# A change to a kernel

A Trainium2 kernel in Tile for eight cores. Each change is traced through the code before it is run; then its result is given, and at the end why.

## The inputs

From the reference program:

~~~python
D_MODEL = 1024
BATCH = 1
SEQ = 512
DEPTH = 2
CHUNK = 64
N_MIXERS = 2
FOX_HEADS = 16
FOX_HEAD_DIM = D_MODEL // FOX_HEADS
FOX_Q_BLOCK = 128
FOX_IN = 3 * D_MODEL + FOX_HEADS
GLA_HEADS = 4
GLA_KEY_DIM = D_MODEL // 2
GLA_VAL_DIM = D_MODEL
GLA_DK = GLA_KEY_DIM // GLA_HEADS
GLA_DV = GLA_VAL_DIM // GLA_HEADS
GLA_GATE_RANK = 16
GLA_GATE_TAU = 16.0
GLA_IN = 2 * GLA_KEY_DIM + GLA_VAL_DIM + GLA_GATE_RANK + GLA_VAL_DIM
D_FF = 4 * D_MODEL
EPS = 1e-6
N_FOX_LAYERS = (DEPTH + 1) // 2
N_GLA_LAYERS = DEPTH // 2
kernel_name = 'fox_gla_hybrid_trunk'
_drawn_inputs = setup_float32
def setup_float32(seed: int = 0) -> dict:
    key = jax.random.key(0)
    ks = jax.random.split(key, 14)
    D = D_MODEL
    nrm = jax.random.normal
    x = nrm(ks[0], (BATCH, SEQ, D), jnp.float32)
    fox_w_in = nrm(ks[1], (N_FOX_LAYERS, D, FOX_IN), jnp.float32) * D ** -0.5
    fox_b_f = jax.random.uniform(ks[2], (N_FOX_LAYERS, FOX_HEADS), jnp.float32, 0.0, 3.0)
    fox_w_out = nrm(ks[3], (N_FOX_LAYERS, D, D), jnp.float32) * D ** -0.5
    gla_w_in = nrm(ks[4], (N_GLA_LAYERS, D, GLA_IN), jnp.float32) * D ** -0.5
    gla_w_gate_up = nrm(ks[5], (N_GLA_LAYERS, GLA_GATE_RANK, GLA_KEY_DIM), jnp.float32) * GLA_GATE_RANK ** -0.5
    gla_b_gate = 0.1 * nrm(ks[6], (N_GLA_LAYERS, GLA_KEY_DIM), jnp.float32)
    gla_norm_g = 1.0 + 0.05 * nrm(ks[7], (N_GLA_LAYERS, GLA_DV), jnp.float32)
    gla_w_out = nrm(ks[8], (N_GLA_LAYERS, GLA_VAL_DIM, D), jnp.float32) * GLA_VAL_DIM ** -0.5
    mlp_w_up = nrm(ks[9], (DEPTH, D, D_FF), jnp.float32) * D ** -0.5
    mlp_w_down = nrm(ks[10], (DEPTH, D_FF, D), jnp.float32) * D_FF ** -0.5
    norm_mix_g = 1.0 + 0.05 * nrm(ks[11], (DEPTH, D), jnp.float32)
    norm_mlp_g = 1.0 + 0.05 * nrm(ks[12], (DEPTH, D), jnp.float32)
    norm_final_g = 1.0 + 0.05 * nrm(ks[13], (D,), jnp.float32)
    return {'x': x, 'fox_w_in': fox_w_in, 'fox_b_f': fox_b_f, 'fox_w_out': fox_w_out,
            'gla_w_in': gla_w_in, 'gla_w_gate_up': gla_w_gate_up, 'gla_b_gate': gla_b_gate,
            'gla_norm_g': gla_norm_g, 'gla_w_out': gla_w_out,
            'mlp_w_up': mlp_w_up, 'mlp_w_down': mlp_w_down,
            'norm_mix_g': norm_mix_g, 'norm_mlp_g': norm_mlp_g, 'norm_final_g': norm_final_g}
def setup_float32(seed=0):
    import zlib
    import numpy as np
    out = dict(_drawn_inputs(seed))
    spreads = {}
    factors = {'gla_b_gate': 2.983, 'gla_norm_g': 3.142}
    for name, (base, spread) in spreads.items():
        noise = np.random.default_rng([zlib.crc32(name.encode()), seed]).standard_normal(out[name].shape)
        drawn = base * np.exp(spread * noise) if base else spread * noise
        out[name] = __import__('jax').numpy.asarray(drawn.astype(out[name].dtype))
    for name, factor in factors.items():
        out[name] = (out[name] * factor).astype(out[name].dtype)
    return out
def setup_inputs():
    return {k: jnp.asarray(v).astype(jnp.bfloat16) for k, v in setup_float32(0).items()}
~~~

## The kernel

This version passes the check below. Parts that the changes do not touch are left out, as marked.

~~~python
import numpy as np
from concourse import mybir
import concourse.bass as bass
AF = mybir.ActivationFunctionType
OP = mybir.AluOpType
AX = mybir.AxisListType
BF = mybir.dt.bfloat16
F32 = mybir.dt.float32
U16 = mybir.dt.uint16
D = 1024
KT = 8
NCH = 4
T = 128
TC = 16
EPS = 1e-6
NEG = -1.0e30
ALL = ("core_a", "core_b", "hbm")
INF = 1e9
BIG = 5.0e34
def input_shard_spec():
    return {
        "fox_b_f": (None, ALL),
# ... lines 23 to 33 left out
    ident = (p == f).astype(np.float32)
# ... lines 35 to 46 left out
class _Op:
    def __init__(self, alts, out, ins, dma=None):
        self.alts, self.out, self.ins, self.dma = alts, out, ins, dma
def _n(ap):
    s = 1
    for v in list(ap.shape)[1:]:
        s *= int(v)
    return s
# ... lines 55 to 74 left out
    def __init__(self, name, eng, psum):
        self.name, self.eng, self.psum = name, eng, psum
# ... lines 77 to 85 left out
    def __init__(self, shape, dt, name, need):
        self.shape, self.dt, self.name, self.need = shape, dt, name, need
class _Wait:
    def __init__(self, flag):
        self.flag = flag
class _Stream:
    def __init__(self, gen, prio):
        self.gen, self.prio, self.item = gen, prio, None
class _Sched:
# ... lines 95 to 97 left out
        self.flags, self.live = set(), []
        self.dma = 0.0
        self.psum, self.names = psum, banknames
        self.banks = {i: 0.0 for i in range(8)}
        self.held = {}
        self.cur = None
    def key(self, ap):
        return ap.tensor.name
# ... lines 106 to 157 left out
    def free(self, *tiles):
        for t in tiles:
            k = t[:].tensor.name
            b = self.held.pop(k)
            self.banks[b] = max(self.used.get(k, {"x": 0.0}).values()) + 0.15
    def do(self, item):
        if isinstance(item, _Wait):
            return None
        if isinstance(item, _Bank):
            b = min(self.banks, key=lambda i: self.banks[i])
            del self.banks[b]
            t = self.psum.tile(item.shape, item.dt, name=item.name, tag=f"b{b}")
# ... lines 170 to 174 left out
        return None
    def spawn(self, gen, prio):
        s = _Stream(gen, prio)
        prev, self.cur = self.cur, s
        try:
            s.item = next(gen)
            self.live.append(s)
        except StopIteration:
            pass
        self.cur = prev
    def run(self):
        while self.live:
            es = [(self.est(s.item), s) for s in self.live]
            m = min(e for e, _ in es)
            assert m < INF, "streams wait for each other"
            s = min((q for q in es if q[0] <= m + 0.01), key=lambda q: q[1].prio)[1]
            self.cur = s
            r = self.do(s.item)
            try:
                s.item = s.gen.send(r)
            except StopIteration:
                self.live.remove(s)
def kernel(tc, ins, outs):
    nc = tc.nc
    ET = mybir.EngineType
    with tc.manual_schedule(engines={ET.PE, ET.Activation, ET.DVE, ET.Pool, ET.SP}):
        _body(tc, nc, ins, outs)
def _body(tc, nc, ins, outs):
    out = outs[0]
    x = ins["x"]
    pe, dve, act, sp, pool = nc.tensor, nc.vector, nc.scalar, nc.sync, nc.gpsimd
    banks = set()
    isps = lambda ap: ap.tensor.name in banks
    P_, V_, A_, G_ = (_Eng(n, e, isps) for n, e in (("pe", pe), ("dve", dve), ("act", act), ("pool", pool)))
    SYNC = mybir.DependencyInfo(mybir.DependencyClass.Sync, mybir.DependencyReason.DATA)
    def copy(o, i):
        op = A_.copy(o, i)
        op.alts += V_.tensor_copy(o, i).alts
        return op
    def copy3(o, i):
        op = copy(o, i)
        op.alts += G_.tensor_copy(o, i).alts
        return op
    def mul(o, i, s):
        op = A_.mul(o, i, s)
        op.alts += V_.tensor_scalar(o, i, s, None, OP.mult).alts
        return op
    class _Either:
        def __getattr__(self, meth):
            def call(*a, **k):
                op = getattr(V_, meth)(*a, **k)
                op.alts += getattr(G_, meth)(*a, **k).alts
                return op
            return call
    E_ = _Either()
    tab = _const_table()
    NTAB = tab.shape[1]
    tab_d = nc.inline_tensor(tab, name="ctab")
    NA = 146
    sb = tc.sbuf_pool(name="sb", bufs=1)
    ps = tc.psum_pool(name="ps", bufs=1)
    with sb as sb, ps as ps:
        sd = _Sched(ps, banks)
        def bank(shape, dt, name, *need):
            return _Bank(shape, dt, name, list(need))
        xs = sb.tile([T, D], BF, name="xs")
        sp.dma_start(out=xs[:], in_=x[0, 0:T, :])
        pid = sp.partition_id()
        act.preload_act_table_set("natural_log_exp_and_others")
        ctab = sb.tile([128, NTAB], U16, name="ctab_sb")
        act.dma_start(out=ctab[:, 0:NA], in_=tab_d[:, 0:NA])
        gl = sb.tile([16, 128], BF, name="gl")
        act.dma_start(out=gl[:], in_=ins["norm_mix_g"].rearrange("l (k p) -> (l k) p", p=128))
        wi = ins["fox_w_in"]
        wfq = [sb.tile([128, KT, 128], BF, name=f"wfq{j}") for j in range(3)]
        wfr = sb.tile([128, KT, 2], BF, name="wfr")
        xo = sb.tile([TC, NCH, D], BF, name="xo")
        def load_fox(j):
            sp.dma_start(out=wfq[j][:], in_=wi[0, :, bass.ds(pid * 128 + j * D, 128)].rearrange("(k p) c -> p k c", p=128))
        load_fox(2)
        sp.dma_start(out=xo[:], in_=x[0].rearrange("(c r t) d -> r t c d", c=NCH, t=TC)[bass.ds(pid, 1), :, :, :].squeeze(0))
        load_fox(0)
        load_fox(1)
        sp.dma_start(out=wfr[:], in_=wi[0, :, bass.ds(pid * 2 + 3 * D, 2)].rearrange("(k p) c -> p k c", p=128))
        bf2 = sb.tile([1, 2], BF, name="bf2")
        sp.dma_start(out=bf2[:], in_=ins["fox_b_f"][:, :])
        sp.dma_start(out=ctab[:, NA:], in_=tab_d[:, NA:])
        glb = sb.tile([25, 128], BF, name="glb")
        sp.dma_start(out=glb[0:16, :], in_=ins["norm_mlp_g"].rearrange("l (k p) -> (l k) p", p=128))
        sp.dma_start(out=glb[16:24, :], in_=ins["norm_final_g"].rearrange("(k p) -> k p", p=128))
        sp.dma_start(out=glb[24:25, :], in_=ins["gla_norm_g"][:, :])
        paced = []
        def load(dst, src, big=True, hold=None):
            n = 2 if len(paced) < 4 else 1
            prev = paced[-n] if big and len(paced) >= n else None
            size = _n(dst) * 2 * 128
            dur = size / 170e3 if _n(dst[:, 0:1]) == 128 else size / 330e3
            def fire():
                d = sp.dma_start(out=dst, in_=src)
                if hold is not None:
                    tc.add_manual_dep(d.ins, hold.res.ins.name, SYNC, reason="first exchanges go ahead of the weights")
                if prev is not None:
                    tc.add_manual_dep(d.ins, prev.res.ins.name, SYNC, reason="pace the weight loads")
                return d
            op = _Op([("sp", fire, 0.4)], dst, [prev.out] if prev else ([hold.out] if hold else []),
                     dma=(0.6, dur if big else 0.2, 1.2))
            if big:
                paced.append(op)
            return op
        wfo = sb.tile([128, D], BF, name="wfo")
        sp.dma_start(out=wfo[:], in_=ins["fox_w_out"][0, :, :])
        wup = [[sb.tile([128, 4, 512], BF, name=f"wup{l}{q}") for q in range(2)] for l in range(2)]
        wdn = [[sb.tile([128, 2, D], BF, name=f"wdn{l}{q}") for q in range(2)] for l in range(2)]
        def load_mlp(l, hold=None):
            u = ins["mlp_w_up"][l, :, :].rearrange("(k p) c -> p k c", p=128)
            d = ins["mlp_w_down"][l, :, :].rearrange("(k p) c -> p k c", p=128)
            for q in range(2):
                yield load(wup[l][q][:], u[:, q * 4:(q + 1) * 4, :], hold=hold)
            for q in range(2):
                yield load(wdn[l][q][:], d[:, q * 2:(q + 1) * 2, :])
            sd.flags.add(("wm", l))
        gi = ins["gla_w_in"]
        headi = pid // 2
        wg = [sb.tile([128, KT, 128], BF, name=f"wg{j}") for j in range(4)]
        wz = sb.tile([128, KT, 16], BF, name="wz")
        gu = sb.tile([16, 128], BF, name="gu")
        gub = sb.tile([1, 128], BF, name="gub")
        wgo = sb.tile([128, D], BF, name="wgo")
        def loads(hold):
            yield from load_mlp(0, hold)
            yield load(wz[:], gi[0, :, 2048:2064].rearrange("(k p) c -> p k c", p=128), False)
            yield load(gu[:], ins["gla_w_gate_up"][0, :, :], False)
            yield load(gub[:], ins["gla_b_gate"][:, :], False)
            sd.flags.add("wz")
            for j, off in [(1, headi * 128 + 512), (0, headi * 128), (3, pid * 128 + 1024), (2, pid * 128 + 2064)]:
                yield load(wg[j][:], gi[0, :, bass.ds(off, 128)].rearrange("(k p) c -> p k c", p=128))
            yield load(wgo[:], ins["gla_w_out"][0, :, :])
            sd.flags.add("wg")
            yield from load_mlp(1)
        F = lambda a: a.bitcast(F32)
        cb16 = lambda o, n: ctab[:, o:o + n].bitcast(BF)
        ident = cb16(0, 128)
        stack = cb16(128, 16)
        nm = sb.tile([128, 2], F32, name="nm")
# ... lines 319 to 321 left out
        pairm = cb16(NA + 256, 128)
        gmask = sb.tile([128, 128], U16, name="gmask")
        rst = sb.tile([128, 128], F32, name="rst")
        onesb = sb.tile([128, 128], BF, name="onesb")
        onesf = sb.tile([128, 128], F32, name="onesf")
        epst = sb.tile([128, 1], F32, name="epst")
        epsg = sb.tile([128, 1], F32, name="epsg")
        wfp = sb.tile([128, KT, 128], BF, name="wfp")
        bfr = sb.tile([1, 128], BF, name="bfr")
        qa = [[sb.tile([128, T], BF, name=f"qa{h}{c}") for c in range(NCH)] for h in range(2)]
        ka = [[sb.tile([128, T], BF, name=f"ka{h}{c}") for c in range(NCH)] for h in range(2)]
        vx = [sb.tile([128, 3, 64], BF, name=f"vx{c}") for c in range(NCH)]
        mz = [sb.tile([128, 128], BF, name=f"mz{c}") for c in range(NCH)]
        at = [sb.tile([128, 128], BF, name=f"at{c}") for c in range(NCH)]
        kz = [sb.tile([128, 2, 128], BF, name=f"kz{c}") for c in range(NCH)]
        fc = [sb.tile([128, T], F32, name=f"fc{c}") for c in range(NCH)]
        gT = sb.tile([128, 16], F32, name="gT")
        gT2 = sb.tile([128, 25], F32, name="gT2")
        fb = sb.tile([128, 2], F32, name="fb")
        gb = sb.tile([128, 1], F32, name="gb")
        wc = sb.tile([128, KT, 128], BF, name="wc")
        wzT = sb.tile([16, KT, 128], BF, name="wzT")
        S = sb.tile([128, 128], F32, name="S")
        sk2 = [sb.tile([128, TC], BF, name=f"sk2{c}") for c in range(NCH)]
        pool.memset(onesb[:], 1.0)
        pool.memset(epst[:], EPS)
        pool.memset(epsg[:], EPS * 128)
        pool.memset(bfr[:], 0.0)
        pool.memset(F(wfp[:]), 0.0)
        pool.memset(onesf[:], 1.0)
        hn0 = sb.tile([128, KT, T], BF, name="hn0")
        hres = [sb.tile([128, KT, TC], F32, name=f"h{c}") for c in range(NCH)]
        PW = 1026
        parts, recvs, mys, alls = {}, {}, {}, {}
        for b in range(4):
            for c in range(NCH):
                recvs[b, c] = recvs[0, c] if b == 3 else sb.tile([128, PW if b == 2 else D], BF, name=f"recv{b}{c}")
        for b in range(5):
            for c in range(0 if b else 1, NCH):
                mys[b, c] = sb.tile([128, KT, TC], BF, name=f"my{b}{c}")
                alls[b, c] = sb.tile([128, KT, 128] if b == 4 else [128, 8, KT, TC], BF, name=f"all{b}{c}")
        so = [t[:] for (b, c), t in recvs.items() if b < 3] + [t[:] for t in alls.values()]
        GCOL = {1: (gT2, 0), 2: (gT, 8), 3: (gT2, 8), 4: (gT2, 16)}
        for c in range(NCH):
            for h, (b, mb) in enumerate(((64, 96), (96, 64))):
                pool.memset(F(qa[h][c][64:128, :]), 0.0)
                pool.memset(F(ka[h][c][64:128, :]), 0.0)
                pool.memset(qa[h][c][b:b + 3, :], 1.0)
# ... lines 370 to 374 left out
        for c in range(NCH):
            pool.memset(F(at[c][:]), 0.0)
            pool.memset(F(kz[c][:]), 0.0)
        def tmp(c, name, shape, dt, tag=None):
            return sb.tile(shape, dt, name=f"{name}_{c}", tag=f"{tag or name}_{c}")
        with tc.collective(replica_groups=[list(range(8))], shared_outs=so, sems=36) as cc:
            sems = list(cc.sems)
            def xchg(dst, src, **kw):
                def fire():
                    s = sems.pop(0)
                    inc = cc.remote_dma_broadcast_einops(dst, src, remote_sem=s, **kw)
                    cc.wait_inc(s, inc, acquire=[dst])
                return _Op([("pool", fire, 0.1)], dst, [src], dma=(0.35, 0.73, 0.2))
            def setup():
                pw = yield bank([128, T], F32, "pw")
                while sd.clk["pe"] < 9.0:
                    yield P_.matmul(pw[:], onesb[:], onesb[:], start=True, stop=True)
                sd.free(pw)
            def gains():
# ... lines 394 to 407 left out
            def gains2():
                pgl = yield bank([128, 25], BF, "pgl2", glb[:])
                yield P_.transpose(pgl[:], glb[:], ident[0:25, 0:25])
                yield V_.tensor_copy(gT2[:], pgl[:])
                sd.free(pgl)
                yield V_.tensor_copy(gmask[:], cb16(NA + 384, 128))
            def own():
                N = NCH * TC
# ... lines 416 to 419 left out
                sq0 = sb.tile([128, KT, N], BF, name="sq0")
                yield A_.activation(sq0[:], px[:], AF.Square)
                hg0 = sb.tile([128, KT, N], F32, name="hg0")
# ... lines 423 to 425 left out
                rs0 = sb.tile([128, N], F32, name="rs0")
# ... lines 427 to 436 left out
                sd.spawn(loads(op), (-9, 0))
                sd.cur.prio = (6, 0)
                for c in range(NCH):
                    yield copy(hres[c][:], px[:, :, c * TC:(c + 1) * TC])
                sd.free(px)
            def gateconst():
                yield _Wait("wz")
                pt = yield bank([16, KT, 128], BF, "pwz", wz[:])
                yield [P_.transpose(pt[:, k, :], wz[:, k, :], ident) for k in range(KT)]
                yield copy(wzT[:], pt[:])
                sd.free(pt)
                for q in range(2):
                    pw = yield bank([128, 4, 128], F32, "pwc", wzT[:])
                    yield [P_.matmul(pw[:, k, :], wzT[:, q * 4 + k, :], gu[:], start=True, stop=True) for k in range(4)]
                    yield copy(wc[:, q * 4:(q + 1) * 4, :], pw[:])
                    sd.free(pw)
                pb = yield bank([128, 1], F32, "pgb", gub[:])
                yield P_.matmul(pb[:], gub[:], onesb[0:1, 0:1], start=True, stop=True)
                yield V_.tensor_copy(gb[:], pb[:])
                sd.free(pb)
                sd.flags.add("gconst")
            def pre():
                a = sb.tile([128, 1], F32, name="ssa")
                b = sb.tile([128, 1], F32, name="ssb")
                sq = tmp(0, "sqa", [128, 512], BF, "ls")
                sv = tmp(0, "sqb", [128, 512], BF, "gmn")
                yield A_.activation(sq[:], xs[:, 0:512], AF.Square, accum_out=a[:])
                yield V_.scalar_tensor_tensor(sv[:], xs[:, 512:1024], 1.0, xs[:, 512:1024], OP.mult, OP.mult, accum_out=b[:])
                yield V_.tensor_tensor(a[:], a[:], b[:], OP.add)
                yield A_.activation(a[:], a[:], AF.Ln, bias=epst[:], scale=1.0 / D)
                yield A_.activation(a[:], a[:], AF.Exp, scale=-0.5)
                px = yield bank([128, KT, T], BF, "px", a[:])
                g4 = lambda k0, k1: V_.tensor_tensor(hn0[:, k0:k1, :], px[:, k0:k1, :],
                                                     gT[:, k0:k1].unsqueeze(2).to_broadcast([128, k1 - k0, T]), OP.mult)
                for q in range(2):
                    qs = slice(q * 512, (q + 1) * 512)
                    yield V_.tensor_scalar(xs[:, qs], xs[:, qs], a[:], None, OP.mult)
                    yield [P_.transpose(px[:, k, :], xs[:, k * 128:(k + 1) * 128], ident) for k in range(q * 4, q * 4 + 4)]
                for k in range(3):
                    yield A_.mul(hn0[:, k, :], px[:, k, :], gT[:, k:k + 1])
                yield g4(3, 8)
                sd.free(px)
                sd.flags.add(("hn", 0))
            def boundary(b, c, stage):
                p0 = sd.cur.prio
                sd.cur.prio = (-1, c)
                w = PW if b == 2 else D
                rv = recvs[b, c]
                yield xchg(rv[:], parts[b, c][:, 0:w], rearrange="R (S t) e -> S (R t) e")
                sk = stack
                if b == 2:
                    pq = yield bank([128, 1], F32, f"pq{c}", rv[:])
                    yield [P_.matmul(pq[:], pairm, rv[:, D + j:D + j + 1], start=(j == 0), stop=(j == 1)) for j in range(2)]
                    l1 = tmp(c, "l1", [128, 1], F32)
                    yield A_.activation(l1[:], pq[:], AF.Ln, bias=epsg[:], scale=1.0 / 256)
                    sd.free(pq)
                    yield A_.activation(l1[:], l1[:], AF.Exp, scale=-0.5)
                    sk = tmp(c, "sk", [128, TC], BF)
                    yield V_.tensor_scalar(sk[:], stack, l1[:], None, OP.mult)
                    sk = sk[:]
                elif b != 0:
                    sk = sk2[c][:]
                pr = yield bank([128, KT, TC], F32, f"pr{b}{c}", rv[:], sk)
                yield [P_.matmul(pr[:, k, :], rv[:, k * 128:(k + 1) * 128], sk, start=True, stop=True) for k in range(KT)]
                h = hres[c]
                yield V_.tensor_tensor(h[:], pr[:], h[:], OP.add)
                sd.free(pr)
                gt, g0 = GCOL[b + 1]
                gain = gt[:, g0:g0 + 8].unsqueeze(2).to_broadcast([128, KT, TC])
                my = mys[b + 1, c]
                if b in (0, 2):
                    yield V_.tensor_tensor(my[:], h[:], gain, OP.mult)
                    sd.spawn(rownorm(c), (stage, c))
                else:
                    sq = tmp(c, "sq", [128, KT, TC], BF)
                    yield V_.tensor_tensor(sq[:], h[:], h[:], OP.mult)
                    hg = tmp(c, "hg", [128, KT, TC], F32)
                    yield E_.tensor_tensor(hg[:], h[:], gain, OP.mult)
                    pss = yield bank([128, TC], F32, f"pss{b}{c}", sq[:])
                    yield [P_.matmul(pss[:], onesb[:], sq[:, k, :], start=(k == 0), stop=(k == KT - 1)) for k in range(KT)]
                    rs = tmp(c, "rs", [128, TC], F32)
                    yield A_.activation(rs[:], pss[:], AF.Ln, bias=epst[:], scale=1.0 / D)
                    sd.free(pss)
                    yield A_.activation(rs[:], rs[:], AF.Exp, scale=-0.5)
                    yield V_.tensor_tensor(my[:], hg[:], rs[:].unsqueeze(1).to_broadcast([128, KT, TC]), OP.mult)
                if b == 3:
                    pf = yield bank([128, 128], BF, f"pf{c}", my[:])
                    yield P_.transpose(pf[:], my[:].rearrange("p k t -> p (k t)"), ident)
                    ft = tmp(c, "ft", [128, 128], BF)
                    yield copy(ft[:], pf[:])
                    sd.free(pf)
                    yield xchg(alls[4, c][:], ft[:].rearrange_multi_partition("(k t) d -> k t d", k=8), repeat="R k t d -> S (R t) k d")
                else:
                    yield xchg(alls[b + 1, c][:], my[:], repeat="R p k t -> S p R k t")
                sd.cur.prio = (stage, c)
            def rownorm(c):
                sq = tmp(c, "sq", [128, KT, TC], BF)
                yield E_.tensor_tensor(sq[:], hres[c][:], hres[c][:], OP.mult)
                pss = yield bank([128, TC], F32, f"prn{c}", sq[:])
                yield [P_.matmul(pss[:], onesb[:], sq[:, k, :], start=(k == 0), stop=(k == KT - 1)) for k in range(KT)]
                rs = tmp(c, "rs", [128, TC], F32)
                yield A_.activation(rs[:], pss[:], AF.Ln, bias=epst[:], scale=1.0 / D)
                sd.free(pss)
                yield A_.activation(rs[:], rs[:], AF.Exp, scale=-1.0)
                yield E_.tensor_tensor(sk2[c][:], rs[:], stack, OP.mult)
            def new_part(b, c):
                if (b, c) not in parts:
                    parts[b, c] = sb.tile([128, PW], BF, name=f"part{b}{c}", tag=f"part{c}")
                return parts[b, c]
            def out_proj(b, c, lhs, w):
                pt = new_part(b, c)
                n = len(lhs)
                for hf in range(2):
                    po = yield bank([128, 512], F32, f"po{b}{c}{hf}", lhs[-1])
                    for f in range(n):
                        yield P_.matmul(po[:], lhs[f], w(f, hf), start=(f == 0), stop=(f == n - 1))
                    sd.spawn(evac(b, c, hf, po), sd.cur.prio)
                yield _Wait(("ev", b, c, 0))
                yield _Wait(("ev", b, c, 1))
            def evac(b, c, hf, po):
                yield copy(parts[b, c][:, hf * 512:(hf + 1) * 512], po[:])
                sd.free(po)
                sd.flags.add(("ev", b, c, hf))
            R = slice(64, 99)
            def fchain(c, pf):
                a = tmp(c, "fa", [128, T], F32, "rr")
                mn = tmp(c, "fmn", [128, T], F32, "bb")
                yield A_.activation(a[R, :], pf[R, :], AF.Abs, bias=fb[R, 0:1])
                yield A_.activation(mn[R, :], pf[R, :], AF.Relu, bias=fb[R, 1:2], scale=-1.0)
                sd.free(pf)
                yield A_.activation(a[R, :], a[R, :], AF.Exp, scale=-1.0)
                yield A_.activation(a[R, :], a[R, :], AF.Ln, bias=1.0)
                yield E_.tensor_tensor(a[R, :], a[R, :], mn[R, :], OP.add)
                if c:
                    yield _Wait(("c", c - 1))
                cn = fc[c]
                yield V_.tensor_tensor_scan(cn[R, :], onesf[R, :], a[R, :],
                                            0.0 if c == 0 else fc[c - 1][R, T - 1:T], OP.mult, OP.add)
                sd.flags.add(("c", c))
                hi = tmp(c, "fhi", [128, T], BF, "km")
                yield copy3(hi[R, :], cn[R, :])
                t1 = tmp(c, "ft1", [128, T], F32, "bc")
                yield V_.scalar_tensor_tensor(t1[R, :], hi[R, :], nm1[R, :], cn[R, :], OP.mult, OP.add)
                mid = tmp(c, "fmid", [128, T], BF, "qm")
                yield copy3(mid[R, :], t1[R, :])
                for h, b in ((0, 64), (1, 96)):
                    r = slice(b, b + 3)
                    yield V_.scalar_tensor_tensor(ka[h][c][r, :], mid[r, :], nm2[r, :], t1[r, :], OP.mult, OP.add)
                sd.flags.add(("f", c))
# ... lines 586 to 603 left out
            def fox(c):
                hn = alls[0, c] if c else hn0
                rhs = (lambda k: hn[:, :, k, :]) if c else (lambda k: hn[:, k, :])
                pr = sd.cur.prio
                yield _Wait(("hn", c))
                for j in (2, 0, 1):
                    pj = yield bank([128, T], F32, f"pj{c}{j}", hn[:], wfq[j][:])
                    yield [P_.matmul(pj[:], wfq[j][:, k, :], rhs(k), start=(k == 0), stop=(k == KT - 1))
                           for k in range(KT)]
                    sd.spawn(qkv(c, j, pj), pr)
                    if j == 2:
                        yield _Wait("fconst")
                        pf = yield bank([128, T], F32, f"pff{c}", hn[:], wfp[:])
                        yield [P_.matmul(pf[:], wfp[:, k, :], rhs(k), start=(k == 0), stop=(k == KT - 1))
                               for k in range(KT)]
                        sd.spawn(fchain(c, pf), (-1, c))
                for j in range(3):
                    yield _Wait(("qkv", c, j))
                yield _Wait(("f", c))
                if c:
                    yield _Wait(("kv", c - 1))
# ... lines 625 to 650 left out
                yield from out_proj(0, c, [oT[:]], lambda f, hf: wfo[:, hf * 512:(hf + 1) * 512])
            def qkv(c, j, pj):
                if j == 2:
                    vT = tmp(c, "vT", [128, T], BF)
                    yield copy(vT[:], pj[:])
                    sd.free(pj)
                    pv = yield bank([128, T], BF, f"pv{c}", vT[:])
                    yield P_.transpose(pv[:], vT[:], ident)
                    yield copy(vx[c][:, 0:3:2, :], pv[:].rearrange("p (h d) -> p h d", h=2))
                    sd.free(pv)
                else:
                    for h in range(2):
                        src = pj[h * 64:(h + 1) * 64, :]
                        yield (mul(qa[h][c][0:64, :], src, 0.125) if j == 0 else copy(ka[h][c][0:64, :], src))
                    sd.free(pj)
                sd.flags.add(("qkv", c, j))
# ... lines 667 to 694 left out
            GT = {}
            def gate(c, pg):
                ls = tmp(c, "ls", [128, 2, T], F32)
                mn = tmp(c, "gmn", [128, 2, T], F32)
                yield A_.activation(ls[:, 0, :], pg[:, 0, :], AF.Abs, bias=gb[:])
                yield V_.tensor_scalar(mn[:, 0, :], pg[:, 0, :], gb[:], 0.0, OP.add, OP.min)
                yield A_.activation(ls[:, 0, :], ls[:, 0, :], AF.Exp, scale=-1.0)
                yield A_.activation(ls[:, 0, :], ls[:, 0, :], AF.Ln, bias=1.0)
                yield E_.tensor_tensor(ls[:, 0, :], mn[:, 0, :], ls[:, 0, :], OP.subtract)
                bb = tmp(c, "bb", [128, 2, 64], F32)
                yield V_.tensor_tensor_scan(bb[:].rearrange("p a b -> p (a b)"), rst[:], ls[:, 0, :], 0.0, OP.mult, OP.add)
                bc = tmp(c, "bc", [128, 2, 64], F32)
                yield V_.tensor_tensor(bc[:], bb[:], bb[:, :, 31:32].to_broadcast([128, 2, 64]), OP.subtract)
                eq = tmp(c, "eq", [128, T], F32)
                ek = tmp(c, "ek", [128, T], F32)
                yield A_.activation(ek[:], bc[:].rearrange("p a b -> p (a b)"), AF.Exp, scale=-1.0 / 16)
                yield A_.activation(eq[:], bc[:].rearrange("p a b -> p (a b)"), AF.Exp, scale=1.0 / 16)
                ee = tmp(c, "ee", [128, 2, 2], F32)
                yield A_.activation(ee[:], bb[:, :, 31:64:32], AF.Exp, scale=1.0 / 16)
                GT[c] = (eq, ek, ee)
                sd.flags.add(("gate", c))
            def silu(c, pg):
                ls = tmp(c, "lr", [128, T], F32)
                sr = tmp(c, "mr2", [128, T], F32, "sr")
# ... lines 719 to 737 left out
            def gla(c):
                hn = alls[2, c]
                pr = sd.cur.prio
                def proj(name, w, bt=None):
                    pj = yield bank([128, 2, T] if bt else [128, T], F32, f"{name}{c}", hn[:], w[:])
                    yield [P_.matmul(pj[:, 0, :] if bt else pj[:], w[:, k, :], hn[:, :, k, :],
                                     start=(k == 0), stop=(k == KT - 1)) for k in range(KT)]
                    return pj
                yield _Wait("wg")
                yield _Wait("gconst")
                pg = yield from proj("pgg", wc, True)
                sd.spawn(gate_free(c, pg), (-1, c))
                pk0 = yield from proj("pgk", wg[1])
                pq0 = yield from proj("pgq", wg[0])
                pv0 = yield from proj("pgv0", wg[3])
                sd.spawn(gv(c, pv0), pr)
# ... lines 754 to 803 left out
                yield _Wait(("ss", c))
            def gate_free(c, pg):
                g = gate(c, pg)
                n = 0
                for it in g:
                    yield it
                    n += 1
                    if n == 2:
                        sd.free(pg)
# ... lines 813 to 818 left out
            def sumsq(c, po):
                o2 = tmp(c, "o2", [128, T], BF)
                yield A_.activation(o2[:], po[:], AF.Square)
                sd.free(po)
                pt = new_part(2, c)
                pss = yield bank([128, 1], F32, f"pgss{c}", o2[:])
                yield P_.matmul(pss[:], o2[:], onesb[:, 0:1], start=True, stop=True)
                yield V_.tensor_copy(pt[:, D:D + 1], pss[:])
                yield V_.scalar_tensor_tensor(pt[:, D + 1:D + 2], pss[:], 1.0, pt[:, D:D + 1], OP.mult, OP.subtract)
                sd.free(pss)
                sd.flags.add(("ss", c))
            def chunk(c):
                yield from fox(c)
                yield from boundary(0, c, 1)
                yield from mlp(0, c)
                yield from boundary(1, c, 2)
                yield from gla(c)
                yield from boundary(2, c, 3)
                yield from mlp(1, c)
                yield from boundary(3, c, 4)
                a = alls[4, c]
                o = out[0, c * T:(c + 1) * T, :]
                yield _Op([("sp", lambda: sp.dma_start(out=o, in_=a[:].rearrange("p k d -> p (k d)")), 0.4)],
                          o, [a[:]])
            for t, v in ((xs, 2.6), (wfq[2], 5.2), (xo, 5.6), (wfq[0], 7.0), (wfq[1], 8.4), (wfr, 8.9), (gl, 3.5),
                         (ctab, 2.9), (bf2, 9.0), (onesb, 0.3), (glb, 10.0), (wfo, 10.0)):
                sd.ready[t[:].tensor.name] = v
            sd.dma = 8.9
            sd.clk["pool"] = 3.0
            sd.spawn(gains(), (-3, 0))
            sd.spawn(pre(), (-3, 1))
            sd.spawn(own(), (-2, 0))
            sd.ready[mys[0, 1][:].tensor.name] = 0.0
            for c in range(NCH):
                sd.spawn(chunk(c), (0, c))
            sd.spawn(gains2(), (6, 0))
            sd.spawn(gateconst(), (6, 1))
            sd.spawn(setup(), (9, 0))
            sd.run()
~~~

## The check

Each version is built for the chip and then run in the instruction-level simulator with its race detector on. The run must end, and the outputs must be finite and agree with the reference within bounds. A version can fail by a data race, a semaphore race, a deadlock, NaN or inf, wrong values, a read of memory that it has not written, or a refusal by the build. The simulator fills memory that was never written with NaN and refuses most reads of bytes that still belong to an earlier tile. Tile gives a tile its slot at its first write; tiles of one tag take their slots in the order in which the code first writes them, while other ready work may be reordered; a deadlock over slots is found when the kernel is built. The race detector takes semaphore waits and drains, with what follows from them, as order. Queue order serves between TensorE's matmuls and transposes, except in the row-tile case below; on another engine it does not order a compute instruction's write after an earlier compute instruction's read, whatever the distance. It also counts as data races, when nothing orders them, two engines on one PSUM bank and 32-partition quadrant, reads included; two matmuls from different row tiles of one tiling mode into one bank and quadrant; and two Pool instructions in which different Q7 cores both read or both write the same 16 partitions, the cores being counted from each operand's start partition. A wait on an engine's compute instruction covers its earlier compute instructions. Most reads of SBUF or PSUM bytes last written under another tensor's name are refused, padding included.

## Change 1, to the kernel above

~~~diff
--- before.py
+++ after.py
@@ -254,10 +254,10 @@
         load_fox(2)
         sp.dma_start(out=xo[:], in_=x[0].rearrange("(c r t) d -> r t c d", c=NCH, t=TC)[bass.ds(pid, 1), :, :, :].squeeze(0))
         load_fox(0)
+        sp.dma_start(out=wfr[:], in_=wi[0, :, bass.ds(pid * 2 + 3 * D, 2)].rearrange("(k p) c -> p k c", p=128))
         load_fox(1)
-        sp.dma_start(out=wfr[:], in_=wi[0, :, bass.ds(pid * 2 + 3 * D, 2)].rearrange("(k p) c -> p k c", p=128))
         bf2 = sb.tile([1, 2], BF, name="bf2")
-        sp.dma_start(out=bf2[:], in_=ins["fox_b_f"][:, :])
+        act.dma_start(out=bf2[:], in_=ins["fox_b_f"][:, :])
         sp.dma_start(out=ctab[:, NA:], in_=tab_d[:, NA:])
         glb = sb.tile([25, 128], BF, name="glb")
         sp.dma_start(out=glb[0:16, :], in_=ins["norm_mlp_g"].rearrange("l (k p) -> (l k) p", p=128))
@@ -296,15 +296,14 @@
         gi = ins["gla_w_in"]
         headi = pid // 2
         wg = [sb.tile([128, KT, 128], BF, name=f"wg{j}") for j in range(4)]
-        wz = sb.tile([128, KT, 16], BF, name="wz")
-        gu = sb.tile([16, 128], BF, name="gu")
-        gub = sb.tile([1, 128], BF, name="gub")
+        wz = sb.tile([128, KT, 128], BF, name="wz")
+        gu = sb.tile([128, 128], BF, name="gu")
         wgo = sb.tile([128, D], BF, name="wgo")
         def loads(hold):
             yield from load_mlp(0, hold)
-            yield load(wz[:], gi[0, :, 2048:2064].rearrange("(k p) c -> p k c", p=128), False)
-            yield load(gu[:], ins["gla_w_gate_up"][0, :, :], False)
-            yield load(gub[:], ins["gla_b_gate"][:, :], False)
+            yield load(wz[:, :, 0:16], gi[0, :, 2048:2064].rearrange("(k p) c -> p k c", p=128), False)
+            yield load(gu[0:16, :], ins["gla_w_gate_up"][0, :, :], False)
+            yield load(gu[32:33, :], ins["gla_b_gate"][:, :], False)
             sd.flags.add("wz")
             for j, off in [(1, headi * 128 + 512), (0, headi * 128), (3, pid * 128 + 1024), (2, pid * 128 + 2064)]:
                 yield load(wg[j][:], gi[0, :, bass.ds(off, 128)].rearrange("(k p) c -> p k c", p=128))
@@ -338,13 +337,12 @@
         gT = sb.tile([128, 16], F32, name="gT")
         gT2 = sb.tile([128, 25], F32, name="gT2")
         fb = sb.tile([128, 2], F32, name="fb")
-        gb = sb.tile([128, 1], F32, name="gb")
-        wc = sb.tile([128, KT, 128], BF, name="wc")
-        wzT = sb.tile([16, KT, 128], BF, name="wzT")
         S = sb.tile([128, 128], F32, name="S")
         sk2 = [sb.tile([128, TC], BF, name=f"sk2{c}") for c in range(NCH)]
         pool.memset(onesb[:], 1.0)
         pool.memset(epst[:], EPS)
+        pool.memset(F(wz[:]), 0.0)
+        pool.memset(F(gu[:]), 0.0)
         pool.memset(epsg[:], EPS * 128)
         pool.memset(bfr[:], 0.0)
         pool.memset(F(wfp[:]), 0.0)
@@ -353,14 +351,22 @@
         hres = [sb.tile([128, KT, TC], F32, name=f"h{c}") for c in range(NCH)]
         PW = 1026
         parts, recvs, mys, alls = {}, {}, {}, {}
+        def pieces(b, c):
+            end = PW if b == 2 else D
+            return [(0, 512), (512, end)] if b and c == NCH - 1 else [(0, end)]
         for b in range(4):
             for c in range(NCH):
-                recvs[b, c] = recvs[0, c] if b == 3 else sb.tile([128, PW if b == 2 else D], BF, name=f"recv{b}{c}")
+                recvs[b, c] = [sb.tile([128, e - a], BF, name=f"recv{b}{c}{a}")
+                               if b < 3 or c == NCH - 1 else recvs[0, c][0] for a, e in pieces(b, c)]
         for b in range(5):
             for c in range(0 if b else 1, NCH):
-                mys[b, c] = sb.tile([128, KT, TC], BF, name=f"my{b}{c}")
-                alls[b, c] = sb.tile([128, KT, 128] if b == 4 else [128, 8, KT, TC], BF, name=f"all{b}{c}")
-        so = [t[:] for (b, c), t in recvs.items() if b < 3] + [t[:] for t in alls.values()]
+                n = KT + 1 if b == 2 else KT
+                mys[b, c] = sb.tile([128, n, TC], BF, name=f"my{b}{c}")
+                alls[b, c] = sb.tile([128, KT, 128] if b == 4 else [128, 8, n, TC], BF, name=f"all{b}{c}")
+                if b == 2:
+                    pool.memset(mys[b, c][:, KT, :], 0.0)
+                    pool.memset(mys[b, c][32:33, KT, :], 1.0)
+        so = [t[:] for (b, c), ts in recvs.items() for t in ts if b < 3 or c == NCH - 1] + [t[:] for t in alls.values()]
         GCOL = {1: (gT2, 0), 2: (gT, 8), 3: (gT2, 8), 4: (gT2, 16)}
         for c in range(NCH):
             for h, (b, mb) in enumerate(((64, 96), (96, 64))):
@@ -377,14 +383,15 @@
             pool.memset(F(kz[c][:]), 0.0)
         def tmp(c, name, shape, dt, tag=None):
             return sb.tile(shape, dt, name=f"{name}_{c}", tag=f"{tag or name}_{c}")
-        with tc.collective(replica_groups=[list(range(8))], shared_outs=so, sems=36) as cc:
+        with tc.collective(replica_groups=[list(range(8))], shared_outs=so, sems=40) as cc:
             sems = list(cc.sems)
             def xchg(dst, src, **kw):
+                ex = 0.73 * _n(dst) / 1024
                 def fire():
                     s = sems.pop(0)
                     inc = cc.remote_dma_broadcast_einops(dst, src, remote_sem=s, **kw)
                     cc.wait_inc(s, inc, acquire=[dst])
-                return _Op([("pool", fire, 0.1)], dst, [src], dma=(0.35, 0.73, 0.2))
+                return _Op([("pool", fire, 0.1)], dst, [src], dma=(0.35, ex, 0.2))
             def setup():
                 pw = yield bank([128, T], F32, "pw")
                 while sd.clk["pe"] < 9.0:
@@ -439,22 +446,11 @@
                 for c in range(NCH):
                     yield copy(hres[c][:], px[:, :, c * TC:(c + 1) * TC])
                 sd.free(px)
-            def gateconst():
-                yield _Wait("wz")
-                pt = yield bank([16, KT, 128], BF, "pwz", wz[:])
-                yield [P_.transpose(pt[:, k, :], wz[:, k, :], ident) for k in range(KT)]
-                yield copy(wzT[:], pt[:])
-                sd.free(pt)
-                for q in range(2):
-                    pw = yield bank([128, 4, 128], F32, "pwc", wzT[:])
-                    yield [P_.matmul(pw[:, k, :], wzT[:, q * 4 + k, :], gu[:], start=True, stop=True) for k in range(4)]
-                    yield copy(wc[:, q * 4:(q + 1) * 4, :], pw[:])
-                    sd.free(pw)
-                pb = yield bank([128, 1], F32, "pgb", gub[:])
-                yield P_.matmul(pb[:], gub[:], onesb[0:1, 0:1], start=True, stop=True)
-                yield V_.tensor_copy(gb[:], pb[:])
-                sd.free(pb)
-                sd.flags.add("gconst")
+            def evac0(px0, n):
+                for k in range(n):
+                    yield A_.mul(hn0[:, k, :], px0[:, k, :], gT[:, k:k + 1])
+                sd.free(px0)
+                sd.flags.add("hn0a")
             def pre():
                 a = sb.tile([128, 1], F32, name="ssa")
                 b = sb.tile([128, 1], F32, name="ssb")
@@ -465,28 +461,35 @@
                 yield V_.tensor_tensor(a[:], a[:], b[:], OP.add)
                 yield A_.activation(a[:], a[:], AF.Ln, bias=epst[:], scale=1.0 / D)
                 yield A_.activation(a[:], a[:], AF.Exp, scale=-0.5)
-                px = yield bank([128, KT, T], BF, "px", a[:])
-                g4 = lambda k0, k1: V_.tensor_tensor(hn0[:, k0:k1, :], px[:, k0:k1, :],
-                                                     gT[:, k0:k1].unsqueeze(2).to_broadcast([128, k1 - k0, T]), OP.mult)
-                for q in range(2):
-                    qs = slice(q * 512, (q + 1) * 512)
+                KA = 3
+                px0 = yield bank([128, KA, T], BF, "px0", a[:])
+                px1 = yield bank([128, KT - KA, T], BF, "px1", a[:])
+                for k0, k1, px in ((0, KA, px0), (KA, KT, px1)):
+                    qs = slice(k0 * 128, k1 * 128)
                     yield V_.tensor_scalar(xs[:, qs], xs[:, qs], a[:], None, OP.mult)
-                    yield [P_.transpose(px[:, k, :], xs[:, k * 128:(k + 1) * 128], ident) for k in range(q * 4, q * 4 + 4)]
-                for k in range(3):
-                    yield A_.mul(hn0[:, k, :], px[:, k, :], gT[:, k:k + 1])
-                yield g4(3, 8)
-                sd.free(px)
+                    yield [P_.transpose(px[:, k - k0, :], xs[:, k * 128:(k + 1) * 128], ident) for k in range(k0, k1)]
+                sd.spawn(evac0(px0, KA), (-3, 1))
+                yield V_.tensor_tensor(hn0[:, KA:KT, :], px1[:], gT[:, KA:KT].unsqueeze(2).to_broadcast([128, KT - KA, T]), OP.mult)
+                sd.free(px1)
+                yield _Wait("hn0a")
                 sd.flags.add(("hn", 0))
             def boundary(b, c, stage):
                 p0 = sd.cur.prio
                 sd.cur.prio = (-1, c)
-                w = PW if b == 2 else D
-                rv = recvs[b, c]
-                yield xchg(rv[:], parts[b, c][:, 0:w], rearrange="R (S t) e -> S (R t) e")
+                ps_ = pieces(b, c)
+                rvs = recvs[b, c]
+                if len(ps_) == 1:
+                    yield xchg(rvs[0][:], parts[b, c][0], rearrange="R (S t) e -> S (R t) e")
+                else:
+                    yield _Wait(("sent", b, c))
+                rv = lambda k: rvs[k * 128 // 512 if len(ps_) > 1 else 0][:, k * 128 % (512 if len(ps_) > 1 else D):][:, 0:128]
+                last = rvs[-1]
+                n0 = ps_[-1][0]
                 sk = stack
                 if b == 2:
-                    pq = yield bank([128, 1], F32, f"pq{c}", rv[:])
-                    yield [P_.matmul(pq[:], pairm, rv[:, D + j:D + j + 1], start=(j == 0), stop=(j == 1)) for j in range(2)]
+                    pq = yield bank([128, 1], F32, f"pq{c}", last[:])
+                    yield [P_.matmul(pq[:], pairm, last[:, D - n0 + j:D - n0 + j + 1], start=(j == 0), stop=(j == 1))
+                           for j in range(2)]
                     l1 = tmp(c, "l1", [128, 1], F32)
                     yield A_.activation(l1[:], pq[:], AF.Ln, bias=epsg[:], scale=1.0 / 256)
                     sd.free(pq)
@@ -496,16 +499,17 @@
                     sk = sk[:]
                 elif b != 0:
                     sk = sk2[c][:]
-                pr = yield bank([128, KT, TC], F32, f"pr{b}{c}", rv[:], sk)
-                yield [P_.matmul(pr[:, k, :], rv[:, k * 128:(k + 1) * 128], sk, start=True, stop=True) for k in range(KT)]
+                pr = yield bank([128, KT, TC], F32, f"pr{b}{c}", rvs[0][:], sk)
+                for q in range(2):
+                    yield [P_.matmul(pr[:, k, :], rv(k), sk, start=True, stop=True) for k in range(q * 4, q * 4 + 4)]
                 h = hres[c]
                 yield V_.tensor_tensor(h[:], pr[:], h[:], OP.add)
                 sd.free(pr)
                 gt, g0 = GCOL[b + 1]
                 gain = gt[:, g0:g0 + 8].unsqueeze(2).to_broadcast([128, KT, TC])
-                my = mys[b + 1, c]
+                my = mys[b + 1, c][:, 0:KT, :]
                 if b in (0, 2):
-                    yield V_.tensor_tensor(my[:], h[:], gain, OP.mult)
+                    yield V_.tensor_tensor(my, h[:], gain, OP.mult)
                     sd.spawn(rownorm(c), (stage, c))
                 else:
                     sq = tmp(c, "sq", [128, KT, TC], BF)
@@ -518,16 +522,22 @@
                     yield A_.activation(rs[:], pss[:], AF.Ln, bias=epst[:], scale=1.0 / D)
                     sd.free(pss)
                     yield A_.activation(rs[:], rs[:], AF.Exp, scale=-0.5)
-                    yield V_.tensor_tensor(my[:], hg[:], rs[:].unsqueeze(1).to_broadcast([128, KT, TC]), OP.mult)
+                    yield V_.tensor_tensor(my, hg[:], rs[:].unsqueeze(1).to_broadcast([128, KT, TC]), OP.mult)
                 if b == 3:
-                    pf = yield bank([128, 128], BF, f"pf{c}", my[:])
-                    yield P_.transpose(pf[:], my[:].rearrange("p k t -> p (k t)"), ident)
+                    pf = yield bank([128, 128], BF, f"pf{c}", my)
+                    yield P_.transpose(pf[:], my.rearrange("p k t -> p (k t)"), ident)
                     ft = tmp(c, "ft", [128, 128], BF)
                     yield copy(ft[:], pf[:])
                     sd.free(pf)
                     yield xchg(alls[4, c][:], ft[:].rearrange_multi_partition("(k t) d -> k t d", k=8), repeat="R k t d -> S (R t) k d")
                 else:
-                    yield xchg(alls[b + 1, c][:], my[:], repeat="R p k t -> S p R k t")
+                    if b == 1:
+                        yield _Wait("wz")
+                        pz = yield bank([128, TC], F32, f"pz{c}", my, wz[:])
+                        yield [P_.matmul(pz[:], wz[:, k, :], my[:, k, :], start=(k == 0), stop=(k == KT - 1)) for k in range(KT)]
+                        yield copy(mys[2, c][0:16, KT, :], pz[0:16, :])
+                        sd.free(pz)
+                    yield xchg(alls[b + 1, c][:], mys[b + 1, c][:], repeat="R p k t -> S p R k t")
                 sd.cur.prio = (stage, c)
             def rownorm(c):
                 sq = tmp(c, "sq", [128, KT, TC], BF)
@@ -541,21 +551,36 @@
                 yield E_.tensor_tensor(sk2[c][:], rs[:], stack, OP.mult)
             def new_part(b, c):
                 if (b, c) not in parts:
-                    parts[b, c] = sb.tile([128, PW], BF, name=f"part{b}{c}", tag=f"part{c}")
+                    ps_ = pieces(b, c)
+                    tg = "s" if len(ps_) > 1 else ""
+                    parts[b, c] = [sb.tile([128, 514 if tg else PW], BF, name=f"part{b}{c}{a}", tag=f"part{c}{a}{tg}")[:, 0:e - a]
+                                   for a, e in ps_]
                 return parts[b, c]
             def out_proj(b, c, lhs, w):
-                pt = new_part(b, c)
+                new_part(b, c)
                 n = len(lhs)
                 for hf in range(2):
                     po = yield bank([128, 512], F32, f"po{b}{c}{hf}", lhs[-1])
                     for f in range(n):
                         yield P_.matmul(po[:], lhs[f], w(f, hf), start=(f == 0), stop=(f == n - 1))
-                    sd.spawn(evac(b, c, hf, po), sd.cur.prio)
+                    sd.spawn(evac(b, c, hf, po), (-1, c))
                 yield _Wait(("ev", b, c, 0))
                 yield _Wait(("ev", b, c, 1))
             def evac(b, c, hf, po):
-                yield copy(parts[b, c][:, hf * 512:(hf + 1) * 512], po[:])
+                pt = parts[b, c]
+                if len(pt) == 1:
+                    yield copy(pt[0][:, hf * 512:(hf + 1) * 512], po[:])
+                else:
+                    for q in range(2):
+                        yield copy(pt[hf][:, q * 256:(q + 1) * 256], po[:, q * 256:(q + 1) * 256])
                 sd.free(po)
+                if len(pt) > 1:
+                    if hf and b == 2:
+                        yield _Wait(("ss", c))
+                    if hf:
+                        yield _Wait(("sent0", b, c))
+                    yield xchg(recvs[b, c][hf][:], pt[hf], rearrange="R (S t) e -> S (R t) e")
+                    sd.flags.add(("sent" if hf else "sent0", b, c))
                 sd.flags.add(("ev", b, c, hf))
             R = slice(64, 99)
             def fchain(c, pf):
@@ -606,17 +631,16 @@
                 rhs = (lambda k: hn[:, :, k, :]) if c else (lambda k: hn[:, k, :])
                 pr = sd.cur.prio
                 yield _Wait(("hn", c))
-                for j in (2, 0, 1):
-                    pj = yield bank([128, T], F32, f"pj{c}{j}", hn[:], wfq[j][:])
-                    yield [P_.matmul(pj[:], wfq[j][:, k, :], rhs(k), start=(k == 0), stop=(k == KT - 1))
-                           for k in range(KT)]
-                    sd.spawn(qkv(c, j, pj), pr)
-                    if j == 2:
+                for j in (2, 0, 3, 1):
+                    if j == 3:
                         yield _Wait("fconst")
-                        pf = yield bank([128, T], F32, f"pff{c}", hn[:], wfp[:])
-                        yield [P_.matmul(pf[:], wfp[:, k, :], rhs(k), start=(k == 0), stop=(k == KT - 1))
-                               for k in range(KT)]
-                        sd.spawn(fchain(c, pf), (-1, c))
+                    w = wfp if j == 3 else wfq[j]
+                    pj = yield bank([128, T], F32, f"pj{c}{j}", hn[:], w[:])
+                    yield [P_.matmul(pj[:], w[:, k, :], rhs(k), start=(k == 0), stop=(k == KT - 1)) for k in range(KT)]
+                    if j == 3:
+                        sd.spawn(fchain(c, pj), (-1, c))
+                    else:
+                        sd.spawn(qkv(c, j, pj), pr)
                 for j in range(3):
                     yield _Wait(("qkv", c, j))
                 yield _Wait(("f", c))
@@ -696,8 +720,8 @@
             def gate(c, pg):
                 ls = tmp(c, "ls", [128, 2, T], F32)
                 mn = tmp(c, "gmn", [128, 2, T], F32)
-                yield A_.activation(ls[:, 0, :], pg[:, 0, :], AF.Abs, bias=gb[:])
-                yield V_.tensor_scalar(mn[:, 0, :], pg[:, 0, :], gb[:], 0.0, OP.add, OP.min)
+                yield A_.activation(ls[:, 0, :], pg[:], AF.Abs)
+                yield V_.tensor_scalar(mn[:, 0, :], pg[:], 0.0, None, OP.min)
                 yield A_.activation(ls[:, 0, :], ls[:, 0, :], AF.Exp, scale=-1.0)
                 yield A_.activation(ls[:, 0, :], ls[:, 0, :], AF.Ln, bias=1.0)
                 yield E_.tensor_tensor(ls[:, 0, :], mn[:, 0, :], ls[:, 0, :], OP.subtract)
@@ -744,8 +768,8 @@
                                      start=(k == 0), stop=(k == KT - 1)) for k in range(KT)]
                     return pj
                 yield _Wait("wg")
-                yield _Wait("gconst")
-                pg = yield from proj("pgg", wc, True)
+                pg = yield bank([128, T], F32, f"pgg{c}", hn[:], gu[:])
+                yield P_.matmul(pg[:], gu[:], hn[:, :, KT, :], start=True, stop=True)
                 sd.spawn(gate_free(c, pg), (-1, c))
                 pk0 = yield from proj("pgk", wg[1])
                 pq0 = yield from proj("pgq", wg[0])
@@ -820,11 +844,12 @@
                 o2 = tmp(c, "o2", [128, T], BF)
                 yield A_.activation(o2[:], po[:], AF.Square)
                 sd.free(po)
-                pt = new_part(2, c)
+                pt = new_part(2, c)[-1]
+                d0 = D - pieces(2, c)[-1][0]
                 pss = yield bank([128, 1], F32, f"pgss{c}", o2[:])
                 yield P_.matmul(pss[:], o2[:], onesb[:, 0:1], start=True, stop=True)
-                yield V_.tensor_copy(pt[:, D:D + 1], pss[:])
-                yield V_.scalar_tensor_tensor(pt[:, D + 1:D + 2], pss[:], 1.0, pt[:, D:D + 1], OP.mult, OP.subtract)
+                yield V_.tensor_copy(pt[:, d0:d0 + 1], pss[:])
+                yield V_.scalar_tensor_tensor(pt[:, d0 + 1:d0 + 2], pss[:], 1.0, pt[:, d0:d0 + 1], OP.mult, OP.subtract)
                 sd.free(pss)
                 sd.flags.add(("ss", c))
             def chunk(c):
@@ -840,8 +865,8 @@
                 o = out[0, c * T:(c + 1) * T, :]
                 yield _Op([("sp", lambda: sp.dma_start(out=o, in_=a[:].rearrange("p k d -> p (k d)")), 0.4)],
                           o, [a[:]])
-            for t, v in ((xs, 2.6), (wfq[2], 5.2), (xo, 5.6), (wfq[0], 7.0), (wfq[1], 8.4), (wfr, 8.9), (gl, 3.5),
-                         (ctab, 2.9), (bf2, 9.0), (onesb, 0.3), (glb, 10.0), (wfo, 10.0)):
+            for t, v in ((xs, 2.6), (wfq[2], 5.2), (xo, 5.6), (wfq[0], 7.0), (wfq[1], 8.9), (wfr, 7.4), (gl, 3.5),
+                         (ctab, 2.9), (bf2, 4.5), (onesb, 0.3), (glb, 10.0), (wfo, 10.0)):
                 sd.ready[t[:].tensor.name] = v
             sd.dma = 8.9
             sd.clk["pool"] = 3.0
@@ -852,6 +877,5 @@
             for c in range(NCH):
                 sd.spawn(chunk(c), (0, c))
             sd.spawn(gains2(), (6, 0))
-            sd.spawn(gateconst(), (6, 1))
             sd.spawn(setup(), (9, 0))
             sd.run()
~~~

### Trace

1. The hunks in order.
- Loads: `wfr` moves ahead of `wfq1`; `bf2` moves to the `act` queue.
- Weights: `wz` becomes [128,8,128] and `gu` [128,128]; both are zeroed on Pool. DMAs fill `wz[:, :, 0:16]`, `gu[0:16]` and `gu[32:33]` (bias).
- `gb`, `wc`, `wzT`, `gub` and `gateconst` are removed.
- `pieces`: chunk 3 at b=1..3 is split at column 512; `recvs` and `parts` become lists.
- `mys[2,c]` and `alls[2,c]` gain a ninth k slot; `sems` goes from 36 to 40.
- `pre` uses banks `px0`/`px1` and stream `evac0`.
- `boundary` reads pieces and adds `pz`.
- `evac` sends the split pieces.
- `fox` order is 2,0,3,1.
- `gate` drops the bias; `gla` makes `pg` with one matmul.
- `sumsq` indexes the last piece.

2. Early loads. Is `bf2` legal on `act`? The Trainium skill's DMA page calls a plain copy issued from ACT an HWDGE copy, and no cast is involved (BF to BF). `fox` waits `"fconst"` before `wfp` is used; the lines that build `wfp` are left out, but they read `wfr` and `bf2` under the same names. The `sd.ready` numbers steer issue order.

3. Zeroed weights. `pool.memset(F(wz[:]), 0.0)` covers all 2048 bytes per partition, and then the DMA writes columns 0..15 of each k. The memset is traced first, so the DMA gets a write-after-write wait from Tile's tracking. `gu` is likewise fully written: rows 0..15 weights, row 32 bias, the other rows zero.

4. The constant row. `pool.memset(mys[b, c][:, KT, :], 0.0)` is followed by `pool.memset(mys[b, c][32:33, KT, :], 1.0)`. Counted from the start partition, core 0 writes partition 32 in the second, while core 2 wrote it in the first. Can they race? The GPSIMD page says Pool program order is no barrier between cores and asks for a semaphore wait. The two name overlapping bytes of one tile, so Tile's write-after-write tracking supplies that wait; `manual_schedule` leaves the semaphores to Tile. Start partition 32 is a quadrant start.

5. The gate values. At b=1, `my` is `mys[2,c][:, 0:KT, :]`, written as `hg` times `rs`, so it is normalised. `pz` [128,16] accumulates 8 matmuls with start at k=0 and stop at k=7; its rows 0..15 are z and the rest zero. `copy(mys[2, c][0:16, KT, :], pz[0:16, :])` overwrites zeros only; row 32 stays 1. The exchange `R p k t -> S p R k t` maps [128,9,16] to [128,8,9,16], matching `alls[2,c]`.
Then `P_.matmul(pg[:], gu[:], hn[:, :, KT, :]...)` contracts 128 rows: rows 0..15 give z times the gate-up weights, row 32 gives 1 times bias. That equals the old `wc` product plus `gb`; only the place of the bf16 rounding changes. `gate` then takes Abs and min of `pg[:]` [128,128] without bias, which is consistent.

6. Removed waits. `"gconst"` goes with its setter. `gla` still waits `"wg"`, which `loads` sets after `"wz"`, hence after the `gu` loads are issued; Tile adds the DMA waits. The `pz` matmuls sit behind `_Wait("wz")`. `loads` runs in its own stream and depends on no boundary at b=1, so no cycle arises there.

7. Pieces by hand.
- c=0, b=2: one piece (0,1026); `n0=0`, so the statistics sit at columns 1024 and 1025.
- c=3, b=0: one piece (0,1024).
- c=3, b=2: (0,512) and (512,1026); `last` is 514 wide, `D-n0=512`, so the statistics are at 512 and 513. `sumsq` uses `d0=1024-512=512`, which agrees.
- `rv(0)` is piece 0 columns 0..127, `rv(3)` 384..511, `rv(4)` piece 1 from 0, `rv(7)` piece 1 384..511. All are in range.
- b=3 with c<3 reuses `recvs[0,c][0]`; c=3 owns two new tiles, and `so` includes them through `c == NCH - 1`.

8. Part slots. For c<3 the tag `part{c}0` serves b=0..3. For c=3, `part30` serves b=0; `part30s` and `part3512s` serve b=1,2,3, each one slot of [128,514]. Could b=2's tile take a slot whose old tile is still to be read in code order? `boundary` at b=1 waits `("sent",1,3)`, set after both sends were issued, and `gla` follows. Release then waits for those sends. At b=1 and b=3 only 512 columns are sent and `[:, 0:e - a]` excludes the unwritten two; at b=2 `sumsq` writes both.

9. Streams in `evac`, c=3, b=2. hf=0 copies two quarters, frees `po`, sends and sets `sent0`. hf=1 waits `("ss",3)`, then `sent0`, then sends and sets `sent`. `out_proj` itself waits for both `ev` flags, so `sumsq` must be spawned before or outside that call. Its spawn is in left-out lines of `gla`; `sumsq` calls `new_part` itself, so it does not need `out_proj` first. No printed line shows a cycle. The bank is freed before these waits, so none is held across them.

10. Bank conflicts in `evac`. The two quarter copies may go to ACT and DVE, both reading one bank. The PSUM page makes that a collision, reads included. They read one tile `po`, and Tile's bank tracker serialises a same-bank pair of engines within a tensor.

11. `pre`. `px0` holds k=0..2 and `px1` k=3..7, 768 and 1280 bytes, each within a 2 KiB bank. ACT writes `hn0` 0..2 and DVE 3..7 from different banks. `("hn",0)` is set only after `"hn0a"`, which follows all three `A_.mul`. `gT` is written by `gains` (left out); its consumers still come after all transposes.

12. Semaphores. Boundaries use 4·4·2=32, the splits add 3, and the exchanges of `own` for chunks 1..3 (lines left out) would make 38, under 40. The old count by the same sum is 35 under 36. Every core runs the same order, and each exchange pops its own semaphore.

13. Space. Growth: `wz` +1792, receive pieces about +2048, parts about +2112, `alls[2]` +1024, `mys[2]` +128; removals `wc`, `wzT` −4096 and `gub`, `gb` about −288. Net is about 2.7 KiB; the total cannot be formed because tiles are left out.

14. `fox`: j=3 uses `wfp`, and `fchain` frees it; the waits on j=0..2 and `("f",c)` are intact.

15. Weighing. No fault is established. The riskiest new access is the gate matmul over all 128 rows of the ninth slot, closed by the full memset of `mys[2,c][:, KT, :]` and of `gu`. Next is the `ss` wait in `evac`, whose partner spawn is unseen. The forecast is a pass.

Verdict before the run: it passes the check (chance of passing: 86 in 100).

### Result

The version passed the check.

## Why change 1 passed

A near version deadlocked:

~~~text
concourse.bass_interp.DeadlockException: Deadlock detected!
Tile recv330_225 (needed by I-324, InstRemoteDMABroadcastHostgenTriggerAnt from kernel.py::386) is waiting for a slot of tag 'recv030' of pool 'sb' (bufs=1); all of that tag's slots are held by recv030_214.
If the tiles on a line above must be live at the same time, raise bufs= for their tag or give some of them another tag.
Core 0, ins I-325, InstRegisterAlu from kernel.py::386 deadlocked waiting for instruction I-324, InstRemoteDMABroadcastHostgenTriggerAnt from kernel.py::386 to start in instruction I-325
[cut]
~~~

From that version to this one:

~~~diff
--- before.py
+++ after.py
@@ -357,5 +357,5 @@
         for b in range(4):
             for c in range(NCH):
-                recvs[b, c] = [sb.tile([128, e - a], BF, name=f"recv{b}{c}{a}", tag=f"recv{b if b in (1, 2) else 0}{c}{a}")
+                recvs[b, c] = [sb.tile([128, e - a], BF, name=f"recv{b}{c}{a}")
                                if b < 3 or c == NCH - 1 else recvs[0, c][0] for a, e in pieces(b, c)]
         for b in range(5):
~~~

The place where the near version broke is the slots of the receive tiles. The split gives chunk 3 two new tiles at b=3, `recv330` and `recv33512`, where the old kernel reused `recvs[0, c]`. In the passing version `sb.tile([128, e - a], BF, name=f"recv{b}{c}{a}")` sets no `tag=`, and every name is distinct. Without `offset=`, tiles share slots only under one tag, and a tile without `tag=` goes by its name, as the tiles of `wfq` and `hres` in this `bufs=1` pool already do, so each has its own slot; for c below 3, b=3 takes the same tile object `recvs[0, c][0]`, so no second tile asks for a slot.

The near version set `tag=f"recv{b if b in (1, 2) else 0}{c}{a}"`. For b=3, c=3, a=0 that is `recv030`, the tag of the b=0 tile; b=3's a=512 gives `recv03512`, used by nothing else. The pool has `bufs=1`. The message names exactly this pair: `recv330_225` waits for the slot of `recv030`, held by `recv030_214`.

The message puts the waiting instruction at line 386, which by the hunk header is the `with tc.collective(...)` line that takes `shared_outs=so`. Both tiles are in `so`, so the statement that takes all of `so` asks for the second tile's slot while the first tile still holds it. Part tiles, which do share tags, stand outside `so`, and the version passed with them.

On a chip. No chip run of this version is shown, and a pass in the simulator leaves that open.

The trace in hindsight. Step 7 came nearest to the deciding lines, "c=3 owns two new tiles, and `so` includes them", but did not test their tags; step 8 tested slots for the parts only. The near run shows that the receive tiles needed that test.

Recounted: step 12's boundaries give 32 plus 3 splits, and step 13's sum is 7104 minus 4384, or 2720 bytes, about 2.7 KiB. The exchanges of `own` in step 12, the spawn of `sumsq` in step 9, and `gains` and the `wfp` build in steps 2 and 11 rested on left-out lines; the pass settles that, on the simulated runs, none of them failed. The sharing of the gate matmul's rows in steps 4 and 5 is settled likewise.

To carry over. When a change turns a reused receive tile into new ones listed in `shared_outs`, write out each tile's tag for every loop index and check that no two tiles of a `bufs=1` tag must be live together.
